# A change to a kernel

A Trainium2 kernel in raw Bass. Each change is traced through the code before it is run; then its result is given, and at the end why.

## The inputs

From the reference program:

~~~python
D_MODEL = 1024
BATCH = 1
SEQ = 256
DEPTH = 2
GRID_W = 64
CTX_LEN = 256
N_MOD = 9
D_FF = 2816
RMS_EPS = 1e-6
NEG_INF = -1e30
ROPE_THETA = 10000.0
N_MIX_GROUPS = 4
GROUP_W = D_MODEL // N_MIX_GROUPS
MIX_W = N_MIX_GROUPS * GROUP_W
MLA_HEADS = 4
MLA_NOPE = 64
MLA_ROPE = 32
MLA_V = GROUP_W // MLA_HEADS
MLA_Q_LORA = 256
MLA_KV_LORA = 128
MLA_QBLK = 128
NAT_HEADS = 4
NAT_HD = GROUP_W // NAT_HEADS
NAT_KR = 8
NAT_KC = 16
GDN_HEADS = 4
GDN_DK = 64
GDN_DV = GROUP_W // GDN_HEADS
GDN_CHUNK = 64
SSM_HEADS = 4
SSM_P = GROUP_W // SSM_HEADS
SSM_GROUPS = 2
SSM_STATE = 128
SSM_CHUNK = 128
CONV_K = 5
MLA_COLS = MLA_Q_LORA + MLA_KV_LORA + MLA_ROPE
NAT_COLS = 3 * GROUP_W
GDN_QK = GDN_HEADS * GDN_DK
GDN_QKV = 2 * GDN_QK + GDN_HEADS * GDN_DV
GDN_COLS = GDN_QKV + GROUP_W + 4 * GDN_HEADS
SSM_XBC = GROUP_W + 2 * SSM_GROUPS * SSM_STATE
SSM_COLS = GROUP_W + SSM_XBC + 2 * SSM_HEADS
IN_COLS = MLA_COLS + NAT_COLS + GDN_COLS + SSM_COLS
~~~

The reference program's inputs, by name, type and shape:

~~~text
x: float32 [1, 256, 1024]
c: float32 [1, 1024]
ctx: float32 [1, 256, 1024]
c_ctx: float32 [1024]
w_mod: float32 [2, 1024, 9216]
b_mod: float32 [2, 9216]
norm_g: float32 [2, 6, 1024]
ffn1_w1: float32 [2, 1024, 2816]
ffn1_w3: float32 [2, 1024, 2816]
ffn1_w2: float32 [2, 2816, 1024]
ffn2_w1: float32 [2, 1024, 2816]
ffn2_w3: float32 [2, 1024, 2816]
ffn2_w2: float32 [2, 2816, 1024]
w_in: float32 [2, 1024, 3256]
w_out: float32 [2, 1024, 1024]
mla_gq: float32 [2, 256]
mla_gkv: float32 [2, 128]
mla_wuq: float32 [2, 256, 384]
mla_wukv: float32 [2, 128, 512]
mla_gout: float32 [2, 256]
nat_rpb: float32 [2, 4, 15, 31]
nat_gout: float32 [2, 256]
gdn_conv_w: float32 [2, 5, 768]
gdn_a_log: float32 [2, 2, 4]
gdn_dt_bias: float32 [2, 2, 4]
gdn_gnorm: float32 [2, 64]
ssm_conv_w: float32 [2, 5, 768]
ssm_conv_b: float32 [2, 768]
ssm_a_log: float32 [2, 2, 4]
ssm_dt_bias: float32 [2, 2, 4]
ssm_d: float32 [2, 4]
ssm_gnorm: float32 [2, 256]
~~~

## The kernel

This version passes the check below. Parts that the changes do not touch are left out, as marked.

~~~python
from contextlib import ExitStack
import numpy as np
import concourse.bass as bass
from concourse import mybir
F32 = mybir.dt.float32
F32R = mybir.dt.float32r
ALU = mybir.AluOpType
ACT = mybir.ActivationFunctionType
AX = mybir.AxisListType.X
P = 128
RING = 4
SLOT = 8 * 272
# ... lines 13 to 16 left out
C_COS, C_SIN, C_ROT, C_PAIR, C_LEV = 960, 1216, 1472, 1504, 1536
# ... lines 18 to 22 left out
C_END = C_SPREAD + 2 * P
def constants(grid_w, window, theta, rope, lat):
# ... lines 25 to 42 left out
    quarter = rope // 4
    freqs = theta ** (-np.arange(quarter, dtype=np.float32) / quarter)
    pos = np.arange(lat)
    for h, p in enumerate((pos // grid_w, pos % grid_w)):
        ang = (p[None, :].astype(np.float32) * freqs[:, None]).astype(np.float32)
        for r in range(2):
            at = 64 + h * 2 * quarter + r * quarter
            c[at:at + quarter, C_COS:C_COS + lat] = np.cos(ang)
            c[at:at + quarter, C_SIN:C_SIN + lat] = np.sin(ang)
# ... lines 52 to 57 left out
    for d in range(2):
        for level, s in enumerate(LEVELS):
            size = 1 << s
            same = (j // (2 * size)) == (i // (2 * size))
            lo, hi = (j // size) % 2 == 0, (i // size) % 2 == 1
            m = same & (lo & hi if d == 0 else ~lo & ~hi)
# ... lines 64 to 66 left out
def trunk(nc, out, consts, x, c, ctx, c_ctx, w_mod, b_mod, norm_g, ffn1_w1, ffn1_w3, ffn1_w2,
# ... lines 68 to 74 left out
    LAT, CTX = x.shape[1], ctx.shape[1]
    T = LAT + CTX
    HALF = CTX
    assert LAT == CTX == 256 and D == 1024 and FF == 2816
    NMOD = w_mod.shape[2] // D
    NH = 4
    ROWS, RW = 4, 64
    NT = T // P
# ... lines 83 to 129 left out
    with es:
# ... lines 131 to 136 left out
        cst = sb("cst", [P, C_END])
# ... lines 138 to 151 left out
        mlaw = sb("mlaw", [P, 2 * 384 + 512])
        ps = [es.enter_context(nc.psum_tensor(f"bank{b}", [P, 512], F32)) for b in range(8)]
        sems = {}
        def sem(name):
            if name not in sems:
                sems[name] = es.enter_context(nc.semaphore(name))
            return sems[name]
        ident = cst[:, C_IDENT:C_IDENT + P]
        ones = cst[:, C_ONES:C_ONES + P]
        flip = cst[:, C_FLIP:C_FLIP + P]
        def tri(d):
            return cst[:, C_TRI + d * P:C_TRI + (d + 1) * P]
        def negmask(d):
            return cst[:, C_NEG + d * P:C_NEG + (d + 1) * P]
        def view(at, *shape, parts=slice(0, P)):
# ... lines 167 to 186 left out
        convT = view(0, 12, T)
# ... lines 188 to 191 left out
        cT = view(11360, 3, T)
# ... lines 193 to 200 left out
        mkT = view(15456, NH, T)
# ... lines 202 to 204 left out
        rope_t = uT[:, 4:6, :].rearrange("p b (h n) -> p (b h) n", h=2)
# ... lines 206 to 208 left out
        AT = view(20576, 2, NT, NH * P)
        LT = view(24672, 2, NT, NH * P)
        lane_a = mlaw[:, 0:1024].rearrange("p (a b) -> p a b", a=32)
        lane_b = view(28768, 32, 32)
        lane_c = view(12384, 32, 32)
        lane_p = mlaw[:, 1024:1280]
# ... lines 215 to 220 left out
        b_tm = view(17504, NT, 256)
        v_tm = convT[:, 4:6, :].rearrange("p b (t n) -> p t b n", t=NT)
        x_tm = convT[:, 6:8, :].rearrange("p b (t n) -> p t b n", t=NT)
# ... lines 224 to 228 left out
        vn_g = view(25696, 2, 256)
        kd_g = view(26208, 2, 256)
        tmp_g = view(26720, 2, 256)
        S_s = view(27232, 2, 256)
# ... lines 233 to 235 left out
        xdc = uT[:, 7, :].rearrange("p (d n) -> p d n", d=2)
# ... lines 237 to 256 left out
            def link(ins):
                count[0] += 1
                ins.then_inc(s, 1)
                eng.wait_ge(s, count[0])
# ... lines 261 to 289 left out
        UNITS += [("fm", 8, b * P, P, ("cT", b)) for b in range(2)]
        UNITS += [("fm", 9, 0, P, ("cT", 2)), ("fm", 9, P - 64, 96, ("krT", 0))]
# ... lines 292 to 305 left out
        KK_BANKS, DECAY_BANKS, MLA_BANKS = ((0, 1), (5, 6)), (2, 7), (3, 4)
# ... lines 307 to 310 left out
        QUERY = [("cin", 0), ("cin", 1), ("cin", 10), ("cin", 11), ("cT", 0), ("cT", 1), ("nqkT", 0), ("nqkT", 1)]
# ... lines 312 to 350 left out
        def quadrants(hs):
            return slice(64 * hs[0], P)
# ... lines 353 to 377 left out
        def _(sp):
# ... lines 379 to 422 left out
            sp.dma_start(cst[:, 0:C_LEV], consts[:, 0:C_LEV]).then_inc(head_in, 16)
            sp.dma_start(cst[:, C_FLIP:C_END], consts[:, C_FLIP:C_END]).then_inc(head_in, 16)
# ... lines 425 to 453 left out
            sp.dma_start(cst[:, C_LEV:C_FLIP], consts[:, C_LEV:C_FLIP]).then_inc(params_in, 16)
# ... lines 455 to 457 left out
            for l in range(LAYERS):
# ... lines 459 to 472 left out
                sp.dma_start(mlaw[:, 0:768].rearrange("p (k n) -> p k n", k=2), rows(mla_wuq[l])
                             ).then_inc(mla_w_in, 16)
                sp.dma_start(mlaw[:, 768:1280], mla_wukv[l]).then_inc(mla_w_in, 16)
# ... lines 476 to 495 left out
        def _(pe):
# ... lines 497 to 514 left out
            def mod_turn(g, bank):
                pe.wait_ge(row_copied, g + 1)
                for b in range(2):
                    turned = pe.matmul(bank[:, 256 + 2 * b:258 + 2 * b], mod_row[:, b * P:(b + 1) * P],
                                       cst[:, C_SEL:C_SEL + 2], start=True, stop=True)
                turned.then_inc(row_turned, 1)
            def mod_product(g, bank, bank_free):
# ... lines 522 to 525 left out
                for k in range(KC):
                    at = slice(32 * (k % 4), 32 * (k % 4) + 32)
# ... lines 528 to 539 left out
            def spread(n, bank, hs):
                pe.wait_ge(inverse_ready, n + 1)
                at = quadrants(hs)
                for i in tiles_of(hs):
                    last = pe.matmul(bank[:, i * P:(i + 1) * P],
                                     cst[at, C_TILE + i:C_TILE + i + 1].to_broadcast([P - at.start, P]),
# ... lines 546 to 589 left out
            def ffn(l, f, hs):
# ... lines 591 to 593 left out
                for part in range(PARTS):
                    g0 = FB * i + HB * part
                    for j, n in enumerate(PIECES[f"up{part}", l, f]):
# ... lines 597 to 602 left out
                        for g, k in order:
                            if fresh and g == 0:
                                wait_low(pe, l, 2 * f, k)
                            ws = slice((g * KC + k) * P, (g * KC + k + 1) * P)
# ... lines 607 to 614 left out
                    for j, n in enumerate(PIECES[f"down{part}", l, f]):
# ... lines 616 to 618 left out
                        for k in range(HB):
                            if j == 0:
                                pe.wait_ge(hl_ready, g0 + k + 1 + GATE_CREDIT)
                            ws = slice(k * P, (k + 1) * P)
# ... lines 623 to 625 left out
            def proj(l):
                def product(n, k):
# ... lines 628 to 632 left out
                    ws = slice(k * pw + c0, k * pw + c0 + w)
# ... lines 634 to 637 left out
                    ts = slice(kind * P, (kind + 1) * P)
                    return split_product(bank[:, 0:w], (uTh[:, k, ts], ul_in[:, k, ts]), w_parts,
# ... lines 640 to 673 left out
            def qk_sums(l):
                pe.wait_ge(sem("qk_squared"), 4 * (l + 1))
                for b in range(4):
                    t0 = first_out(l) if b < 2 else 0
                    last = pe.matmul(ps[4][32 * b:32 * b + 32, t0:T], cst[:, C_PAIR:C_PAIR + 32], qksq[:, b, t0:T],
                                     start=True, stop=True)
                last.then_inc(sem("qk_sums"), 1)
            def qk_spread(l, b):
                t0 = first_out(l) if b < 2 else 0
                at = slice(64 * (b // 2), 64 * (b // 2) + 64)
# ... lines 684 to 686 left out
                pe.matmul(ps[QK_BANKS[b]][:, t0:T], cst[at, C_SPREAD + (b % 2) * P:C_SPREAD + (b % 2 + 1) * P],
                          qk_root[at, t0:T], start=True, stop=True).then_inc(sem("qk_spread"), 1)
            def vx_turn(l, i):
# ... lines 690 to 692 left out
                for t in range(NT):
                    last = pe.transpose(ps[VX_BANKS[i]][:, t * P:(t + 1) * P], convT[:, 4 + i, t * P:(t + 1) * P], ident)
# ... lines 695 to 718 left out
            def c_spread(l):
                pe.wait_ge(sem("c_inverse"), l + 1)
                pe.wait_ge(sem("vx_copied"), 4 * (l + 1))
                for m in range(2):
                    for i in tiles_of(halves(l, m == 0)):
                        at = quadrants(halves(l, m == 0))
                        last = pe.matmul(ps[CSPREAD_BANKS[m]][:, i * P:(i + 1) * P],
                                         cst[at, C_TILE + i:C_TILE + i + 1].to_broadcast([P - at.start, P]),
                                         croot[at, m, :], start=True, stop=True)
                last.then_inc(sem("c_spread"), 1)
            def mla_q(l, h):
                t0 = first_out(l)
                if h >= 2:
                    pe.wait_ge(sem("mla_q_copied"), NH * l + h - 1)
                else:
                    pe.wait_ge(sem("c_normed"), l + 1)
                    pe.wait_ge(mla_w_in, 32 * (l + 1))
                wq = mlaw[:, 0:768].rearrange("p (k n) -> p k n", k=2)
                for k in range(2):
                    last = pe.matmul(ps[MLA_BANKS[h % 2]][0:96, t0:T], wq[:, k, h * 96:(h + 1) * 96], cT[:, k, t0:T],
# ... lines 739 to 752 stand in the diff
                                     cT[:, 2, t * P:(t + 1) * P], wv, start=True, stop=True)
                last.then_inc(sem("mla_v"), 1)
# ... lines 755 to 761 stand in the diff
                    last.then_inc(sem("q_turned"), 1)
                pe.wait_ge(sem("q_rotated"), 2 * l + 1)
                pe.matmul(ps[MLA_BANKS[0]][64:96, 0:LAT], rot, krT[64:96, CTX:T], start=True, stop=True
                          ).then_inc(sem("k_turned"), 1)
            def chunks(l):
                for t in range(NT):
                    w0 = (l * NT + t) * 2
                    if t >= 2:
                        pe.wait_ge(sem("lt_ready"), w0 - 2)
                    elif t == 1:
                        pe.wait_ge(sem("c_normed"), l + 1)
                    for i, blk in enumerate((2,) if state_only(l, t) else (2, 0)):
                        for h in range(NH):
                            at = slice(64 * (h % 2), 64 * (h % 2) + 64)
                            last = pe.matmul(ps[KK_BANKS[t % 2][h % 2]][:, (2 * i + h // 2) * P:(2 * i + h // 2 + 1) * P],
                                             convT[at, 2 + h // 2, t * P:(t + 1) * P],
                                             convT[at, blk + h // 2, t * P:(t + 1) * P], start=True, stop=True)
                    last.then_inc(sem("kk_ready"), 1)
                    for d in range(2):
                        if t:
                            pe.wait_ge(sem("dec_ready"), w0 + d - 1)
                        decays(ps[DECAY_BANKS[d]], t, d, 0).then_inc(sem("gr_ready"), 1)
                    if t == 0:
                        mla_q(l, 0)
                        mla_q(l, 1)
# ... lines 787 to 804 stand in the diff
                    if u >= 2:
                        pe.wait_ge(sem("att_exp"), u0 + u - 1)
                    n = keys(t) * P
                    bank = ps[u % 2]
                    if mx == 0:
                        q, k = mqT[0:96, h, t * P:(t + 1) * P], mkT[0:96, h, 0:n]
                    else:
# ... lines 812 to 817 stand in the diff
                                         skip_group_check=True)
                    last.then_inc(sem("att_scores"), 1)
                def turn(u):
                    _, t, _ = units[u]
                    pe.wait_ge(sem("att_exp"), u0 + u + 1)
                    if u >= 2:
                        pe.wait_ge(sem("att_turned_copied"), u0 + u - 1)
                    for b in range(keys(t)):
                        last = pe.transpose(ps[2 + u % 2][:, b * P:(b + 1) * P],
                                            prob[:, u % 2, b * P:(b + 1) * P], ident)
                    last.then_inc(sem("att_turned"), 1)
                def weigh(u):
                    mx, t, h = units[u]
                    v = (mlav, natv)[mx]
                    pe.wait_ge(sem("att_turned_copied"), u0 + u + 1)
# ... lines 833 to 857 left out
            def kb_turn(l, i):
                if i >= 2:
                    pe.wait_ge(sem("kb_copied"), 4 * l + i - 1)
                for t in range(NT):
                    last = pe.transpose(ps[i % 2][:, t * P:(t + 1) * P],
                                        convT[:, (8, 9, 2, 3)[i], t * P:(t + 1) * P], ident)
                last.then_inc(sem("kb_turned"), 1)
            def level_work(l, slot):
# ... lines 866 to 868 left out
                elif slot < 4:
# ... lines 870 to 892 left out
            def levels(l):
                for t in range(NT):
                    w0 = (l * NT + t) * 2
                    for s in range(NLV):
                        c0 = w0 * NLV + 2 * s
                        for d in range(2):
# ... lines 899 to 903 left out
                            for h in range(NH):
                                hs = slice(h * P, (h + 1) * P)
# ... lines 906 to 910 left out
                        for d in range(2):
# ... lines 912 to 914 left out
                            for h in range(NH):
                                hs = slice(h * P, (h + 1) * P)
# ... lines 917 to 924 left out
            def scan(l):
                for n in range(NT):
                    k = l * NT + n
                    ts = [tile_of(d, n) for d in range(2)]
                    if n:
                        pe.wait_ge(sem("sg_ready"), k)
                        for bank, blk in ((ps[0], 2), (ps[1], 0))[:1 if state_only(l, n) else 2]:
                            for d in range(2):
                                for i in range(2):
                                    last = pe.matmul(bank[:, (2 * d + i) * P:(2 * d + i + 1) * P],
                                                     convT[:, blk + i, ts[d] * P:(ts[d] + 1) * P],
# ... lines 936 to 940 left out
                    if outputs:
                        for d in range(2):
                            tk = slice(ts[d] * P, (ts[d] + 1) * P)
                            for g in range(2):
                                last = pe.matmul(ps[5][:, (2 * d + g) * P:(2 * d + g + 1) * P],
                                                 convT[:, 8 + g, tk], convT[:, 10 + g, tk], start=True, stop=True)
                        last.then_inc(sem("bc_ready"), 1)
                        for d in range(2):
                            decays(ps[6 + d], ts[d], d, 1).then_inc(sem("sgr_ready"), 1)
                    mods = mix_mods(l)[2][n]
                    mod_work(*mods, banks=(4,))
                    pe.wait_ge(sem("r_ready"), k + 1)
                    for d in range(2):
                        for h in range(NH):
                            last = pe.matmul(ps[2][:, d * 256 + h * 64:d * 256 + h * 64 + 64],
                                             UT[:, d, ts[d], h * P:(h + 1) * P],
                                             r_g[:, d, h * 64:(h + 1) * 64], start=True, stop=True)
# ... lines 958 to 964 stand in the diff
                                             sc_s[:, d, h * P:(h + 1) * P], xdt[:, d, h * 64:(h + 1) * 64],
                                             start=True, stop=True)
                    for d in range(2):
# ... lines 968 to 991 stand in the diff
                pe.wait_ge(sem("sg_ready"), NT * (l + 1))
                pe.wait_ge(sem("scan_normed"), l + 1)
                for b, src in enumerate((o_tm, o_tm, y_tm, y_tm)):
                    for t in tiles_of(halves(l, True)):
                        last = pe.transpose(ps[b][:, t * P:(t + 1) * P],
                                            src[:, t, (b % 2) * P:(b % 2 + 1) * P], ident)
                    last.then_inc(sem("scan_feature_major"), 1)
            def out_proj(l, hs):
                t0 = HALF * hs[0]
                for m in range(KC):
                    j, b = divmod(m, 2)
                    split = SPLIT[PIECES["out", l][j]]
                    if b == 0:
                        pe.wait_ge(wl_ready, split + 1)
                    pe.wait_ge(y_copied, y_before(l, 1) + m - 1 + Y_CREDIT)
                    for k in range(KC):
                        if m == 0:
                            wait_low(pe, l, "out", k)
                        ws = slice(k * 256 + b * P, k * 256 + (b + 1) * P)
# ... lines 1011 to 1052 left out
        def _(act):
# ... lines 1054 to 1155 left out
            def ffn(l, f, hs):
                t0 = HALF * hs[0]
                i = 2 * l + f
                for part in range(PARTS):
# ... lines 1160 to 1177 left out
                    for j in range(KC):
                        if j < KC - 1:
                            round_piece(down[j + 1], HB * P)
                        elif part + 1 < PARTS:
# ... lines 1182 to 1186 left out
            def proj(l):
                def convolved(j):
                    for n, unit in enumerate(UNITS):
                        to, b = unit[4]
                        if unit[1] == j and to == "cin":
                            act.wait_ge(conv_done, 12 * l + b + 1)
                            bias = prm[:, l, 180 + b - 6:181 + b - 6] if b >= 6 else 0.0
                            c = convT[:, b, first_of(l, unit[4]):T]
                            A(c, c, ACT.Silu, bias=bias).then_inc(conv_act, 1)
                        elif unit[1] == j and to in ("zgG", "zgS") and not gates_only(l, unit[4]):
# ... lines 1197 to 1199 left out
                for n, (kind, j, c0, w, (to, b)) in enumerate(UNITS):
# ... lines 1201 to 1210 left out
                    elif to == "krT":
                        dst, src = krT[64:96, :], bank[64:96, :]
                    elif to in ("cT", "nqkT"):
                        t0 = first_of(l, (to, b))
                        dst, src = {"cT": cT, "nqkT": nqkT}[to][:, b, t0:T], bank[:, t0:T]
# ... lines 1216 to 1239 left out
            def qk_squares(l):
                for b in range(4):
                    t0 = first_out(l) if b < 2 else 0
                    act.wait_ge(conv_act, 12 * l + b + 1)
                    A(qksq[:, b, t0:T], convT[:, b, t0:T], ACT.Square).then_inc(sem("qk_squared"), 1)
# ... lines 1245 to 1249 left out
            def vx_out(l, i):
                act.wait_ge(sem("vx_turned"), 4 * l + i + 1)
                A(convT[:, 4 + i, :], ps[VX_BANKS[i]][:, :], ACT.Copy).then_inc(sem("vx_copied"), 1)
# ... lines 1253 to 1258 left out
            def c_squares(l):
# ... lines 1260 to 1262 left out
                for b in range(3):
                    a = 0 if b == 2 else t0
                    A(csq[:, b, a:T], cT[:, b, a:T], ACT.Square).then_inc(sem("c_squared"), 1)
# ... lines 1266 to 1275 left out
            def mla_q(l, h):
                t0 = first_out(l)
                act.wait_ge(sem("mla_q"), NH * l + h + 1)
                A(mqT[0:96, h, t0:T], ps[MLA_BANKS[h % 2]][0:96, t0:T], ACT.Copy, scale=MLA_SCALE
                  ).then_inc(sem("mla_q_copied"), 1)
            def mla_v(l, i):
                act.wait_ge(sem("mla_v"), 2 * l + i + 1)
                A(mlav[:, 2 * i:2 * i + 2, :], ps[MLA_BANKS[i]][:, :].rearrange("p (t n) -> p t n", t=2), ACT.Copy
                  ).then_inc(sem("mla_v_copied"), 1)
            def chunks(l):
# ... lines 1286 to 1295 left out
                mla_v(l, 0)
                mla_v(l, 1)
                for t in range(NT):
                    act.wait_ge(sem("lt_ready"), (l * NT + t) * 2 + 2)
                    for q in range(4):
                        o = slice(32 * q, 32 * q + 32)
# ... lines 1302 to 1305 left out
            def attention(l):
                units = att_units(l)
                u0 = ATT_BEFORE[l]
                N = len(units)
# ... lines 1310 to 1331 left out
                for u in range(N + 4):
                    if u < N:
                        exp(u)
                    if 1 <= u <= N:
# ... lines 1336 to 1338 left out
                    if 1 <= u <= N and att_mod(l, u - 1) is not None:
                        mod_column_out(att_mod(l, u - 1), ps[6])
                    if u < N and att_mod(l, u) is not None:
                        mod_row_out(att_mod(l, u), ps[6])
                squares(N - 1)
# ... lines 1344 to 1347 left out
            def level_work(l, slot):
                if slot < 2:
                    for i in (2 * slot, 2 * slot + 1):
                        act.wait_ge(sem("kb_turned"), 4 * l + i + 1)
                        A((b_tm, b_tm, k_tm, k_tm)[i][:, :, (i % 2) * P:(i % 2 + 1) * P],
                          ps[i % 2][:, :].rearrange("p (t n) -> p t n", t=NT), ACT.Copy).then_inc(sem("kb_copied"), 1)
                elif slot < 4:
# ... lines 1355 to 1372 left out
            def levels(l):
                def spread(dst, src, t):
                    for q in range(4):
                        o = slice(32 * q, 32 * q + 32)
# ... lines 1377 to 1463 left out
        def _(dve):
            meet = meeting(dve)
            link = linked(dve, sem("dve_link"))
            V = nc.vector
            TT, STT, TS = V.tensor_tensor, V.scalar_tensor_tensor, V.tensor_scalar
# ... lines 1469 to 1474 left out
            def setup():
                V.memset(epsc[:, 0:1], EPS)
                V.memset(epsc[:, 1:2], EPS * GDN_SCALE ** -2).then_inc(sem("const_set"), 1)
                for n in range(GATE_CREDIT):
                    V.memset(small[:, 52 + n:53 + n], 0.0).then_inc(gated, 1)
                    V.memset(small[:, 54 + n:55 + n], 0.0).then_inc(hl_ready, 1)
                for n in range(Y_CREDIT):
                    V.memset(small[:, 56 + n:57 + n], 0.0).then_inc(y_copied, 1)
# ... lines 1483 to 1496 left out
            def pre_gains(l, j):
# ... lines 1498 to 1502 left out
                V.memset(small[:, 58:59], 0.0).then_inc(mod_ready, 1)
# ... lines 1504 to 1509 left out
            def norm(n, hs):
                dve.wait_ge(rms_ready, n + 1)
                at = quadrants(hs)
                V.reciprocal(inverse[at, :], root[at, :]).then_inc(inverse_ready, 1)
# ... lines 1514 to 1559 left out
            def ffn(l, f, hs):
# ... lines 1561 to 1563 left out
                for part in range(PARTS):
# ... lines 1565 to 1579 left out
                    for j in range(KC):
                        if j < KC - 1:
                            split_rest(down[j + 1], HB * P)
                        elif part + 1 < PARTS:
# ... lines 1584 to 1587 left out
                        if part == 0:
                            V.tensor_copy(y, bank).then_inc(y_copied, 1)
# ... lines 1590 to 1594 left out
            def conv(l):
                dve.wait_ge(pads_zero, l + 1)
                for j in range(len(IN_PIECES)):
                    if j + 1 < len(IN_PIECES):
                        split_in(l, j + 1)
                    for b in [unit[4][1] for unit in UNITS if unit[1] == j and unit[4][0] == "cin"]:
# ... lines 1601 to 1603 left out
                        dst = convT[:, b, :].rearrange("p (s n) -> p s n", s=2)[:, s0:2]
# ... lines 1605 to 1626 left out
            def qk_inverses(l):
                dve.wait_ge(sem("qk_std"), l + 1)
                t0 = first_out(l)
                if t0:
                    V.reciprocal(qk_root[64:128, 0:t0], qk_root[64:128, 0:t0])
                V.reciprocal(qk_root[:, t0:T], qk_root[:, t0:T]).then_inc(sem("qk_inverse"), 1)
            def qk_scale(l):
                for b in range(4):
                    a = first_out(l) if b < 2 else 0
                    dve.wait_ge(sem("qk_spread"), 4 * l + b + 1)
                    TT(convT[:, b, a:T], convT[:, b, a:T], ps[QK_BANKS[b]][:, a:T], ALU.mult
# ... lines 1638 to 1648 left out
            def gate_steps(l):
                dve.wait_ge(sem("gate_exp"), l + 1)
                link(TS(G[3], G[2], 1.0, None, ALU.add))
                V.memset(small[:, 59:60], 0.0).then_inc(sem("gate_w"), 1)
                link(TS(G[5], G[3], -1.0, None, ALU.add))
                link(TT(G[5], G[2], G[5], ALU.subtract))
                link(V.reciprocal(G[6], G[3]))
# ... lines 1656 to 1658 left out
                link(V.reciprocal(G[7][:, :, 0:8], G[7][:, :, 0:8]))
# ... lines 1660 to 1663 left out
            def gate_cumulated(l):
# ... lines 1665 to 1667 left out
                link(V.tensor_copy(G[8], cum))
                TS(G[1], cum, -1.0, None, ALU.mult)
                V.tensor_copy(G[10], tot)
                link(TT(G[9], tot, G[8], ALU.subtract))
                V.memset(small[:, 59:60], 0.0).then_inc(sem("gates_cumulated"), 1)
            def c_inverses(l):
                dve.wait_ge(sem("c_std"), l + 1)
                at = quadrants(halves(l, True))
                V.reciprocal(croot[at, 0, :], croot[at, 0, :])
                V.reciprocal(croot[:, 1, :], croot[:, 1, :]).then_inc(sem("c_inverse"), 1)
            def c_scale(l):
                dve.wait_ge(sem("c_spread"), l + 1)
                for b in range(3):
                    a = first_out(l) if b < 2 else 0
                    last = STT(cT[:, b, a:T], cT[:, b, a:T], prm[:, l, 186 + b:187 + b],
                               ps[CSPREAD_BANKS[b // 2]][:, a:T], ALU.mult, ALU.mult)
# ... lines 1684 to 1690 stand in the diff
                def parity(a, par):
                    return a.rearrange("p (i r n) -> p r i n", r=2, n=P)[:, par]
                decay = dec[:, t % 2, d, :]
                for par in range(0 if state_only(l, t) else 2):
                    TT(parity(AT[:, d, t, :], par), parity(decay, par),
                       ps[KK_BANKS[t % 2][par]][:, 256:512].rearrange("p (i n) -> p i n", i=2), ALU.mult)
                for h in range(NH):
                    hs = slice(h * P, (h + 1) * P)
# ... lines 1699 to 1708 stand in the diff
                       sin.unsqueeze(1).to_broadcast([32, 2, LAT]), ALU.mult).then_inc(sem("q_rotated"), 1)
# ... lines 1710 to 1717 stand in the diff
                link(V.tensor_copy(mkT[lo, :, :], krT[lo, :].unsqueeze(1).to_broadcast([32, NH, T])))
            def mask_bias(l):
                dve.wait_ge(nat_bias_in, 256 * (l + 1))
                nb = uT[:, 0:4, :].rearrange("p b n -> p (b n)").rearrange("p (r n) -> p r n", n=RW)
                mask = cst[:, C_NATM:C_NATM + RW].unsqueeze(1).to_broadcast([P, 2 * NH * ROWS, RW])
                TT(nb, nb, mask, ALU.add).then_inc(sem("bias_masked"), 1)
            def chunks(l):
# ... lines 1725 to 1735 stand in the diff
                V.memset(flat[2], 0.0)
                dve.wait_ge(sem("diag_copied"), NT * (l + 1))
                link(V.transpose(flat[1], flat[0]))
                link(TT(lane_a[:, :, :], lane_b[:, :, :], lane_b[:, ::-1, ::-1], ALU.add))
                link(V.memset(flat[2][:, 0:1024:33], 1.0))
            def lane_product(j):
                n, w = 31 - j, j + 1
                return lane_p[:, 0:n * w].rearrange("p (x c) -> p x c", x=n)
            def lane_first(j):
                n, w = 31 - j, j + 1
                if j:
                    dve.wait_ge(sem("lane_updated"), lane_count[0])
                TT(lane_product(j), wide(lane_a[:, w:32, j], w), lane_c[:, j:j + 1, 0:w].to_broadcast([P, n, w]),
                   ALU.mult).then_inc(sem("lane_multiplied"), 1)
            def lane_second(j):
# ... lines 1751 to 1756 left out
            def lanes_end(l):
                dve.wait_ge(sem("lane_updated"), lane_count[0])
                link(TS(flat[1], flat[2], cst[:, C_DIR:C_DIR + 1], None, ALU.mult))
                link(STT(lane_b[:, :, :], lane_c[:, ::-1, ::-1], cst[:, C_DIR + 1:C_DIR + 2], lane_b[:, :, :],
                         ALU.mult, ALU.add))
                V.transpose(lane_a[:, :, :], lane_b[:, :, :].rearrange("p x c -> p c x"))
                V.transpose(flat[2], flat[1]).then_inc(sem("lanes_turned"), 1)
            def attention(l):
                units = att_units(l)
                u0 = ATT_BEFORE[l]
                N = len(units)
                def top(u):
                    n = keys(units[u][1]) * P
                    dve.wait_ge(sem("att_scores"), u0 + u + 1)
                    V.tensor_reduce(small[:, u % 4:u % 4 + 1], ps[u % 2][:, 0:n], AX, ALU.max, negate=True
                                    ).then_inc(sem("att_max"), 1)
                def scale(u):
                    mx, t, h = units[u]
                    dve.wait_ge(sem("att_exp"), u0 + u + 1)
                    link(V.reciprocal(small[:, 12 + u % 4:13 + u % 4], small[:, 8 + u % 4:9 + u % 4]))
                    dve.wait_ge(sem("att_weighed"), u0 + u + 1)
                    TS(att_o[:, mx, t, h * 64:(h + 1) * 64], ps[4 + u % 2][:, 0:64],
                       small[:, 12 + u % 4:13 + u % 4], None, ALU.mult).then_inc(sem("att_out"), 1)
# ... lines 1780 to 1785 stand in the diff
                        if i == 0 and u < N:
                            top(u)
                        if i == 1 and u >= 2:
                            scale(u - 2)
                        lane_second(j)
                    if u < N and not len(steps):
                        top(u)
                    if u >= 2 and len(steps) < 2:
                        scale(u - 2)
                lanes_end(l)
            def att_norm(l):
                ts = tiles_of(halves(l, True))
                a, n = ts[0], len(ts)
                o = att_o[:, :, a:a + n, :]
                dve.wait_ge(sem("att_std"), l + 1)
                link(V.reciprocal(rst[:, 0:8], std[:, 0:8]))
# ... lines 1802 to 1818 left out
            def scan(l):
                gl = std[:, 32:48].rearrange("p (t d h) -> p t d h", t=NT, d=2)
                link(V.memset(S_g[:, :, :], 0.0))
                for par in range(2):
                    at = slice(64 * par, 64 * par + 64)
                    for n in range(NT):
                        for d in range(2):
                            src = gates[at, 4, tile_of(d, n), d * 8:d * 8 + 4].rearrange("p (h r) -> p h r", r=2)
                            last = V.tensor_copy(gl[at, n, d, :], src[:, :, par])
                link(last)
                for n in range(NT):
                    k = l * NT + n
                    ts = [tile_of(d, n) for d in range(2)]
                    def gate(i, d, kind):
                        return gates[:, i, ts[d], d * 8 + kind * 4:d * 8 + kind * 4 + 4]
# ... lines 1834 to 1839 left out
                    for d in range(2):
                        if n:
                            last = TT(blocks(r_g[:, d, :]), v_tm[:, ts[d]], blocks(tmp_g[:, d, :]), ALU.subtract)
                        else:
                            last = V.tensor_copy(blocks(r_g[:, d, :]), v_tm[:, ts[d]])
                    last.then_inc(sem("r_ready"), 1)
                    outputs, f = not state_only(l, n), outputs_before(l, n)
                    if outputs:
                        dve.wait_ge(sem("bc_ready"), f + 1)
                    for d in range(2 if outputs else 0):
                        dve.wait_ge(sem("sdec_ready"), 2 * f + d + 1)
                        bc = ps[5][:, d * 256:(d + 1) * 256].rearrange("p (g n) -> p g n", g=2)
                        last = TT(sc_s[:, d, :].rearrange("p (g r n) -> p g r n", g=2, r=2),
                                  sdec[:, d, :].rearrange("p (g r n) -> p g r n", g=2, r=2),
                                  bc.unsqueeze(2).to_broadcast([P, 2, 2, P]), ALU.mult)
                    if outputs:
                        last.then_inc(sem("sc_ready"), 1)
                    dve.wait_ge(sem("vn_solved"), k + 1)
                    for d in range(2):
                        last = TT(heads(vn_g[:, d, :]), heads(ps[2][:, d * 256:d * 256 + 256]),
                                  wide(gates[:, 7, ts[d], d * 4:d * 4 + 4], 64), ALU.mult)
# ... lines 1861 to 1867 stand in the diff
                        last = TT(S_s[:, :, :], S_s[:, :, :], st, ALU.add)
                    else:
                        last = V.tensor_copy(S_s[:, :, :], st)
# ... lines 1871 to 1883 stand in the diff
                        for s_own, at in own:
                            last = TT(s_own, s_own, sg[at], ALU.add)
                    else:
                        for s_own, at in own:
                            last = V.tensor_copy(s_own, sg[at])
                    if not outputs:
                        last.then_inc(sem("sg_ready"), 1)
                    else:
                        add_out(n, ts, o_tm, ps[1], ps[3], tmp_g, [gate(2, d, 0) for d in range(2)],
                                sem("sg_ready"))
                t0 = first_out(l) // P
                nt = NT - t0
                o, y, sq_o, sq_y = o_tm[:, t0:NT, :], y_tm[:, t0:NT, :], fin_sq[:, 0, t0:NT, :], fin_sq[:, 1, t0:NT, :]
                for b in range(2):
                    last = TT(sq_y[:, :, b * P:(b + 1) * P].rearrange("p t (h n) -> p t h n", h=2),
# ... lines 1899 to 1906 left out
                V.tensor_reduce(small[:, 32 + NH * t0:48].rearrange("p (t h) -> p t h", t=nt),
                                sq_o.rearrange("p t (h n) -> p t h n", h=NH), AX, ALU.add)
                V.tensor_reduce(small[:, 48 + 2 * t0:56].rearrange("p (t g) -> p t g", t=nt),
# ... lines 1910 to 1912 left out
                link(V.reciprocal(rst[:, 0:24], std[:, 0:24]))
# ... lines 1914 to 1919 left out
            def add_out(n, ts, out_tm, from_state, within, tmp, egc, done):
                for d in range(2):
                    o = slice(d * 256, d * 256 + 256)
                    first = n % 2 == 0
                    dst = out_tm[:, ts[d], :]
# ... lines 1925 to 1931 left out
                    else:
                        last = V.tensor_copy(dst, within[:, o])
                last.then_inc(done, 1)
            def out_proj(l, hs):
# ... lines 1936 to 1943 left out
                for m in range(KC):
# ... lines 1945 to 1948 left out
                    V.tensor_copy(y, ps[Y_BANKS[m % 2]][:, t0:T]).then_inc(y_copied, 1)
# ... lines 1950 to 1970 left out
        def _(pool):
# ... lines 1972 to 2001 left out
            for l in range(LAYERS):
# ... lines 2003 to 2013 left out
                pool.wait_ge(sem("mla_v"), 2 * (l + 1))
# ... lines 2015 to 2020 left out
                for t in range(NT):
# ... lines 2022 to 2025 left out
                    for s in range(NLV):
                        c0 = w0 * NLV + 2 * s
                        for d in range(2):
                            if t or s:
                                pool.wait_ge(sem("p1_ready"), c0 - 2 + d + 1)
                            at = C_LEV + (d * NLV + s) * P
                            G.tensor_tensor(heads(XT[:, d, :]), heads(LT[:, d, t, :]),
                                            cst[:, at:at + P].unsqueeze(1).to_broadcast([P, NH, P]), ALU.mult
                                            ).then_inc(sem("xt_ready"), 1)
                meet()
                for n in range(NT):
                    k = l * NT + n
                    if n:
                        pool.wait_ge(sem("ys_ready"), k)
                    for d in range(2):
                        t = tile_of(d, n)
                        for b in range(2):
                            G.tensor_tensor(xdt[:, d, b * P:(b + 1) * P].rearrange("p (h n) -> p h n", h=2),
                                            x_tm[:, t, b].rearrange("p (h n) -> p h n", h=2),
# ... lines 2045 to 2060 stand in the diff
                postnorm(l, 1, post_halves(l, 1))
                prenorm(l, 2)
            postnorm(LAYERS - 1, 2, post_halves(LAYERS - 1, 2))
_INS = ['x', 'c', 'ctx', 'c_ctx', 'w_mod', 'b_mod', 'norm_g', 'ffn1_w1', 'ffn1_w3', 'ffn1_w2',
        'ffn2_w1', 'ffn2_w3', 'ffn2_w2', 'w_in', 'w_out', 'mla_gq', 'mla_gkv', 'mla_wuq', 'mla_wukv',
        'mla_gout', 'nat_rpb', 'nat_gout', 'gdn_conv_w', 'gdn_a_log', 'gdn_dt_bias', 'gdn_gnorm',
        'ssm_conv_w', 'ssm_conv_b', 'ssm_a_log', 'ssm_dt_bias', 'ssm_d', 'ssm_gnorm']
def kernel(**inputs):
    import concourse.bacc as _bacc
    from concourse.bass_utils import run_bass_kernel_spmd as _run
    nc = _bacc.Bacc("TRN2", target_bir_lowering=False, num_devices=1)
    arrays, args = {}, {}
    for name in _INS:
        a = np.ascontiguousarray(inputs[name])
        arrays[f"in_{name}_dram"] = a
        args[name] = nc.dram_tensor(f"in_{name}_dram", a.shape, mybir.dt.from_np(a.dtype),
                                    kind="ExternalInput").ap()
    consts = constants(grid_w=64, window=16, theta=10000.0, rope=32, lat=inputs['x'].shape[1])
# ... lines 2079 to 2084 left out
~~~

## The check

Each version is built for the chip and then run in the instruction-level simulator with its race detector on. The run must end, and the outputs must be finite and agree with the reference within bounds. A version can fail by a data race, a semaphore race, a deadlock, NaN or inf, wrong values, a read of memory that it has not written, or a refusal by the build. The simulator fills memory that was never written with NaN and refuses most reads of bytes that still belong to an earlier tile.

## Change 1, to the kernel above

~~~diff
--- before.py
+++ after.py
@@ -739,14 +739,16 @@
                                      start=k == 0, stop=k == 1)
                 last.then_inc(sem("mla_q"), 1)
             def mla_k(l, h):
-                if h < 2:
-                    pe.wait_ge(sem("mla_q_copied"), NH * l + h + 3)
+                if h == 0:
+                    pe.wait_ge(sem("q_rotated"), 2 * (l + 1))
+                elif h == 1:
+                    pe.wait_ge(sem("k_rotated"), l + 1)
                 else:
                     pe.wait_ge(sem("mla_k_copied"), NH * l + h - 1)
-                pe.matmul(ps[MLA_BANKS[h % 2]][0:64, :], mlaw[:, 768 + h * P:768 + h * P + 64], cT[:, 2, :],
+                pe.matmul(ps[MLA_BANKS[(h + 1) % 2]][0:64, :], mlaw[:, 768 + h * P:768 + h * P + 64], cT[:, 2, :],
                           start=True, stop=True).then_inc(sem("mla_k"), 1)
             def mla_v(l, i):
-                pe.wait_ge(sem("mla_k_copied"), NH * l + i + 3)
+                pe.wait_ge(sem("mla_k_copied"), NH * l + 4 - i)
                 wv = mlaw[:, 768:1280].rearrange("p (h n) -> p h n", h=NH)[:, :, 64:128]
                 for t in range(2 * i, 2 * i + 2):
                     last = pe.matmul(ps[MLA_BANKS[i]][:, (t % 2) * 256:(t % 2) * 256 + 256],
@@ -755,7 +757,7 @@
             def mla_rotate(l):
                 rot = cst[64:96, C_ROT:C_ROT + 32]
                 for i in range(2):
-                    pe.wait_ge(sem("mla_v_copied"), 2 * l + i + 1)
+                    pe.wait_ge(sem("mla_q_copied"), NH * l + i + 3)
                     for h in range(2 * i, 2 * i + 2):
                         last = pe.matmul(ps[MLA_BANKS[i]][64:96, (h % 2) * LAT:(h % 2 + 1) * LAT], rot,
                                          mqT[64:96, h, CTX:T], start=True, stop=True)
@@ -787,18 +789,15 @@
                     if t == 1:
                         mla_q(l, 2)
                         mla_q(l, 3)
-                        mla_k(l, 0)
-                        mla_k(l, 1)
+                        mla_rotate(l)
                     if t == 2:
-                        mla_k(l, 2)
-                        mla_k(l, 3)
-                        mla_v(l, 0)
-                        mla_v(l, 1)
-                mla_rotate(l)
+                        for h in range(NH):
+                            mla_k(l, h)
+                mla_v(l, 0)
+                mla_v(l, 1)
             def attention(l):
                 units = att_units(l)
                 u0 = ATT_BEFORE[l]
-                pe.wait_ge(sem("bias_masked"), l + 1)
                 pe.wait_ge(sem("lt_ready"), (l + 1) * NT * 2)
                 def scores(u):
                     mx, t, h = units[u]
@@ -812,6 +811,8 @@
                         at = slice(64 * (h % 2), 64 * (h % 2) + 64)
                         q, k = nqkT[at, h // 2, t * P:(t + 1) * P], nqkT[at, 2 + h // 2, 0:n]
                     biased = mx == 1 and t >= 2
+                    if biased:
+                        pe.wait_ge(sem("bias_masked"), l + 1)
                     last = pe.matmul(bank[:, 0:n], q, k, start=True, stop=not biased, skip_group_check=True)
                     if biased:
                         last = pe.matmul(bank[:, CTX:T], flip, natb[:, t - 2, h, :], start=False, stop=True,
@@ -958,7 +959,10 @@
                     last.then_inc(sem("vn_solved"), 1)
                     if outputs:
                         pe.wait_ge(sem("sc_ready"), outputs_before(l, n) + 1)
-                    pe.wait_ge(sem("xd_ready"), k + 1)
+                    if n < NT - 1:
+                        pe.wait_ge(sem("xd_ready"), (NT - 1) * l + n + 1)
+                    else:
+                        pe.wait_ge(sem("xdt_ready"), 4 * (k + 1))
                     for d in range(2 if outputs else 0):
                         for h in range(NH):
                             last = pe.matmul(ps[6][:, d * 256 + h * 64:d * 256 + h * 64 + 64],
@@ -968,24 +972,27 @@
                         for g in range(2):
                             o = slice(d * 256 + g * P, d * 256 + (g + 1) * P)
                             if n and outputs:
-                                pe.matmul(ps[7][:, o], convT[:, 10 + g, ts[d] * P:(ts[d] + 1) * P],
-                                          S_s[:, d, g * P:(g + 1) * P], start=True, stop=True)
-                            last = pe.matmul(ps[5][:, o], b_tm[:, ts[d], g * P:(g + 1) * P],
-                                             xdc[:, d, g * P:(g + 1) * P], start=True, stop=True)
+                                last = pe.matmul(ps[7][:, o], convT[:, 10 + g, ts[d] * P:(ts[d] + 1) * P],
+                                                 S_s[:, d, g * P:(g + 1) * P], start=True, stop=True)
+                            if n < NT - 1:
+                                last = pe.matmul(ps[5][:, o], b_tm[:, ts[d], g * P:(g + 1) * P],
+                                                 xdc[:, d, g * P:(g + 1) * P], start=True, stop=True)
                     last.then_inc(sem("ys_ready"), 1)
                     pe.wait_ge(sem("vn_ready"), k + 1)
-                    pe.wait_ge(sem("kd_ready"), k + 1)
+                    if n < NT - 1:
+                        pe.wait_ge(sem("kd_ready"), (NT - 1) * l + n + 1)
                     pe.wait_ge(mod_copied, mods[1])
                     for d in range(2):
                         for h in range(NH):
                             hs = slice(h * 64, (h + 1) * 64)
                             if outputs:
-                                pe.matmul(ps[3][:, d * 256 + h * 64:d * 256 + h * 64 + 64],
-                                          AT[:, d, ts[d], h * P:(h + 1) * P], vn_g[:, d, hs],
-                                          start=True, stop=True)
+                                last = pe.matmul(ps[3][:, d * 256 + h * 64:d * 256 + h * 64 + 64],
+                                                 AT[:, d, ts[d], h * P:(h + 1) * P], vn_g[:, d, hs],
+                                                 start=True, stop=True)
                             at = 64 * (h % 2)
-                            last = pe.matmul(ps[4][at:at + 64, (2 * d + h // 2) * 64:(2 * d + h // 2 + 1) * 64],
-                                             kd_g[:, d, hs], vn_g[:, d, hs], start=True, stop=True)
+                            if n < NT - 1:
+                                last = pe.matmul(ps[4][at:at + 64, (2 * d + h // 2) * 64:(2 * d + h // 2 + 1) * 64],
+                                                 kd_g[:, d, hs], vn_g[:, d, hs], start=True, stop=True)
                     last.then_inc(sem("og_ready"), 1)
             def scan_out(l):
                 pe.wait_ge(sem("ss_ready"), NT * (l + 1))
@@ -1684,7 +1691,7 @@
                 last.then_inc(sem("c_normed"), 1)
             def mla_k(l, h):
                 dve.wait_ge(sem("mla_k"), NH * l + h + 1)
-                V.tensor_copy(mkT[0:64, h, :], ps[MLA_BANKS[h % 2]][0:64, :]).then_inc(sem("mla_k_copied"), 1)
+                V.tensor_copy(mkT[0:64, h, :], ps[MLA_BANKS[(h + 1) % 2]][0:64, :]).then_inc(sem("mla_k_copied"), 1)
             def chunk(l, t, d):
                 dve.wait_ge(sem("kk_ready"), l * NT + t + 1)
                 dve.wait_ge(sem("dec_ready"), (l * NT + t) * 2 + d + 1)
@@ -1699,10 +1706,9 @@
                     last = STT(LT[:, d, t, hs], decay[:, hs], gates[:, 7, t, d * 4 + h:d * 4 + h + 1],
                                ps[KK_BANKS[t % 2][h % 2]][:, (h // 2) * P:(h // 2 + 1) * P], ALU.mult, ALU.mult)
                 last.then_inc(sem("lt_ready"), 1)
-            def rope(l):
-                lo = slice(64, 96)
-                cos, sin = cst[lo, C_COS:C_COS + LAT], cst[lo, C_SIN:C_SIN + LAT]
-                rt = rope_t[lo]
+            lo = slice(64, 96)
+            cos, sin, rt = cst[lo, C_COS:C_COS + LAT], cst[lo, C_SIN:C_SIN + LAT], rope_t[lo]
+            def rope_q(l):
                 for i in range(2):
                     dve.wait_ge(sem("q_turned"), 2 * l + i + 1)
                     TT(rt[:, 2 * i:2 * i + 2, :], ps[MLA_BANKS[i]][lo, :].rearrange("p (h n) -> p h n", h=2),
@@ -1710,8 +1716,10 @@
                 q = mqT[lo, :, CTX:T]
                 link(TT(q, q, cos.unsqueeze(1).to_broadcast([32, NH, LAT]), ALU.mult))
                 link(TT(q, q, rt, ALU.add))
+            def rope_k(l):
                 dve.wait_ge(sem("k_turned"), l + 1)
-                link(TT(rt[:, 0, :], ps[MLA_BANKS[0]][lo, 0:LAT], sin, ALU.mult))
+                TT(rt[:, 0, :], ps[MLA_BANKS[0]][lo, 0:LAT], sin, ALU.mult).then_inc(sem("k_rotated"), 1)
+                dve.wait_ge(sem("k_rotated"), l + 1)
                 kr = krT[lo, CTX:T]
                 link(TT(kr, kr, cos, ALU.mult))
                 link(TT(kr, kr, rt[:, 0, :], ALU.add))
@@ -1725,11 +1733,15 @@
                 for t in range(NT):
                     for d in range(2):
                         chunk(l, t, d)
-                        if (t, d) in ((1, 0), (2, 0)):
-                            mla_k(l, 2 * t - 2)
-                            mla_k(l, 2 * t - 1)
-                rope(l)
-                mask_bias(l)
+                        if (t, d) == (1, 1):
+                            rope_q(l)
+                        if (t, d) == (2, 0):
+                            rope_k(l)
+                            mla_k(l, 0)
+                            mla_k(l, 1)
+                        if (t, d) == (2, 1):
+                            mla_k(l, 2)
+                            mla_k(l, 3)
             flat = [lane_a.rearrange("p a b -> p (a b)"), lane_b.rearrange("p a b -> p (a b)"),
                     lane_c.rearrange("p a b -> p (a b)")]
             def lanes_begin(l):
@@ -1780,6 +1792,8 @@
                 for u in range(N + 2):
                     if u == 1:
                         lanes_begin(l)
+                    if u == N // 2 - 2:
+                        mask_bias(l)
                     steps = lane_steps(l, u - 1) if 1 <= u <= N else ()
                     for i, j in enumerate(steps):
                         lane_first(j)
@@ -1861,7 +1875,9 @@
                     last.then_inc(sem("vn_ready"), 1)
                     dve.wait_ge(sem("ys_ready"), k + 1)
                     st = ps[5][:, :].rearrange("p (d n) -> p d n", d=2)
-                    if n:
+                    if n == NT - 1:
+                        pass
+                    elif n:
                         for d in range(2):
                             last = TT(heads(S_s[:, d, :]), heads(S_s[:, d, :]), wide(gate(4, d, 1), 64), ALU.mult)
                         link(last)
@@ -1871,13 +1887,16 @@
                     if not outputs:
                         last.then_inc(sem("ss_ready"), 1)
                     else:
-                        link(last)
+                        if n < NT - 1:
+                            link(last)
                         add_out(n, ts, y_tm, ps[7], ps[6], tmp_s, [gate(2, d, 1) for d in range(2)], sem("ss_ready"))
                     dve.wait_ge(sem("og_ready"), k + 1)
                     sg = ps[4][:, 0:256].rearrange("p (d n) -> p d n", d=4)
                     own = [(S_g[64 * r:64 * r + 64, :, 64 * r:64 * r + 64], slice(64 * r, 64 * r + 64))
                            for r in range(2)]
-                    if n:
+                    if n == NT - 1:
+                        pass
+                    elif n:
                         for s_own, at in own:
                             last = TT(s_own, s_own, wide(std[at, 32 + 4 * n:36 + 4 * n], 64), ALU.mult)
                         link(last)
@@ -2045,16 +2064,20 @@
                                             wide(gates[:, 6, t, d * 8 + 4 + 2 * b:d * 8 + 6 + 2 * b], 64), ALU.mult
                                             ).then_inc(sem("xdt_ready"), 1)
                         pool.wait_ge(sem("xdt_ready"), 4 * k + 2 * d + 2)
+                        if n == NT - 1:
+                            continue
                         last = G.tensor_tensor(heads(xdc[:, d, :]), heads(xdt[:, d, :]),
                                                wide(gates[:, 3, t, d * 8 + 4:d * 8 + 8], 64), ALU.mult)
-                    last.then_inc(sem("xd_ready"), 1)
+                    if n < NT - 1:
+                        last.then_inc(sem("xd_ready"), 1)
                     if n:
                         pool.wait_ge(sem("og_ready"), k)
-                    for d in range(2):
+                    for d in range(2 if n < NT - 1 else 0):
                         t = tile_of(d, n)
                         last = G.tensor_tensor(heads(kd_g[:, d, :]), heads(k_tm[:, t, :]),
                                                wide(gates[:, 3, t, d * 8:d * 8 + 4], 64), ALU.mult)
-                    last.then_inc(sem("kd_ready"), 1)
+                    if n < NT - 1:
+                        last.then_inc(sem("kd_ready"), 1)
                 meet()
                 low_rest(l, "out", HALF * post_halves(l, 1)[0], uT, uh, ul)
                 split_first(PIECES["up0", l, 1][0], 2048)
~~~

### Trace

1. Hunks in the diff's order.
 - PE `mla_k`/`mla_v`: new waits; the `mla_k` bank becomes `MLA_BANKS[(h + 1) % 2]`, where `MLA_BANKS` is (3, 4).
 - PE `mla_rotate`: waits `mla_q_copied` instead of `mla_v_copied`.
 - PE `chunks`: rotate moves to t=1, all `mla_k` to t=2, `mla_v` after the loop.
 - PE `attention`: `bias_masked` wait moves from the start into biased scores.
 - PE `scan`: last trip (n=3) drops the ps[5] and ps[4] state products; `xd_ready`/`kd_ready` now count 3 per layer.
 - DVE: `mla_k` bank; `rope` split into `rope_q`/`rope_k` with new semaphore `k_rotated`; calls moved into the loop of `chunks`; `mask_bias` moved into attention at `u == N // 2 - 2`.
 - DVE `scan`: no S_s or S_g update at n=3.
 - Pool: no `xdc`, `kd_g` or their increments at n=3.

2. Banks 3 and 4 for l=0.
 - `mla_q` h=0..3 uses banks 3, 4, 3, 4.
 - Rotate i=0 writes bank 3 after `mla_q_copied` >= 3, which is h=2 out of bank 3. i=1 writes bank 4 after >= 4.
 - The k turn writes bank 3 after `q_rotated` >= 1, which is DVE's read of bank 3.
 - `mla_k` 0 writes bank 4 after `q_rotated` >= 2, DVE's read of bank 4. `mla_k` 1 writes bank 3 after `k_rotated` >= 1, attached to the TT that reads bank 3.
 - `mla_k` 2 (bank 4) waits copy 1 (h=0, bank 4). `mla_k` 3 (bank 3) waits copy 2 (h=1, bank 3).
 - `mla_v` 0 (bank 3) waits copy 4 (h=3). `mla_v` 1 (bank 4) waits copy 3 (h=2).
 Each bank's last reader precedes its next writer. For l=1 every threshold shifts by 4, 2 or 1 as the formulas give. The DVE copy uses the same (h + 1) % 2.

3. Can PE and DVE block each other in `chunks`? PE at t=1 issues kk and decays before rotate, so DVE can finish chunk(1,1) and reach `rope_q`. Rotate needs `mla_q_copied` 4l+4. The old `mla_k(l, 1)` also asked for 4l+4 at t=1, so ACT delivers that without PE's t=2. PE then waits `q_rotated` 2l+1, which comes from the first TT in `rope_q`. At t=2, PE issues kk and both decays before `mla_k` 0; DVE runs chunk(2,0), `rope_k` (k_turned was issued at t=1), then copies 0 and 1. PE's h=2 and h=3 need only those copies. DVE copies 2 and 3 after chunk(2,1), whose products are already issued. `mla_v` after t=3 needs copies 3 and 4. ACT takes `mla_v` after its printed loop position and before the diagonal copies, as before. No cycle appears.

4. Inputs of the earlier rotation. mqT rows 64:96 are written by ACT and covered by `mla_q_copied`. krT is written in ACT's `proj`, ahead of ACT's `mla_q` copies; the Trainium skill's PSUM page says the ScalarE queue is strict FIFO, and the same wait covers krT. In `rope_q` both `q_turned` waits come before mqT is changed in place; in `rope_k`, `k_turned` precedes the change of krT. The write of `rt[:, 0, :]` is followed by an explicit `dve.wait_ge(sem("k_rotated"), l + 1)` and linked steps before it is read. DVE alone increments `k_rotated`, once per layer. Dropping one `link` leaves its counter consistent because it is local.

5. rope_t is uT[:, 4:6], now written during chunks. PE's proj reads of uT precede kk in program order. Other views in uT are left out; the printed ones are natb in blocks 0:4 and xdc in block 7, both disjoint. The remaining aliases are left out, so no verdict is drawn from them.

6. What did the removed wait at the start of attention protect? mkT rows 64:96 and 0:64, and mqT rotation, are DVE writes. Now they all precede chunk(3,1), whose `lt_ready` raises the count to 8(l+1), and PE waits for exactly that. mkT is therefore complete. ACT's reads of banks 3 and 4 in `mla_v` are no longer waited on through `mla_v_copied`. The turn into ps[3] is at u=1, behind `att_exp`, an ACT increment that follows those copies in ACT's FIFO; weigh into ps[4], and its mlav operand, come behind a turn and hence behind the same wait.

7. lane_c is columns 12384 to 13408; cT block 2 starts at 11360 + 1024 = 12384. `mla_v` reads those bytes, and `lanes_begin` memsets them before its `diag_copied` wait. It runs at u=1, after `top(0)`, which waits `att_scores` u0+1; scores(0) follows `mla_v` on PE, where MATMULs complete in program order. lane_a lies over mlaw; ACT's diagonal copies come after its own `mla_v` waits. Both are closed by these waits.

8. Does the late `mask_bias` deadlock? It runs before `top` at N//2-2: 14 if N=32, 6 if N=16. Before it, DVE needs scores only up to N//2-3. Only mx=1 with t >= 2 waits for it. With units ordered mx=0 first, the first biased unit is 24 of 32, or 8 of 16, so no block. `att_units` is left out; another order, such as t-major with N=16, would put a biased unit at 4. The half-point constant fits the mx-major order, but the printed lines do not prove it. The data side is sound: PE waits `bias_masked` before every biased product, and DVE still waits the 256(l+1) DMA count.

9. Scan counts. For n=0,1,2 in l=0, `xd_ready` and `kd_ready` reach 1, 2, 3; PE asks n+1. In l=1 it asks 4, 5, 6 and Pool supplies them. At n=3 PE waits `xdt_ready` 4(k+1): 16, then 32, against four increments per trip. Pool's `continue` comes after both b products. `last` at n=3: the ps[7] product carries `ys_ready` and the ps[3] product `og_ready`, provided outputs hold at n=3; in the last layer the state-only trips are the context ones, so the final trip has outputs. At n=0 ps[5] and ps[4] products supply `last`.

10. DVE at n=3. Without a state update, `last` is not consumed, since `outputs` routes to `add_out`. Is the missing `link` needed for y_tm? The tiles it adds to were written at n=2; the n=3 `r_ready` increment and the `vn_solved` wait come later, so those writes have completed. ps[6] and ps[7] are covered by `ys_ready`. No later reader needs the final S_s or S_g: S_g is reset by memset and S_s is copied at n=0. Whether a left-out line waits on the old `xd_ready`/`kd_ready` totals is not visible.

11. Forecast: bank rotation, semaphore counts and the last-trip skip all close. The riskiest new access is `mla_k` into banks 4 and 3 while DVE reads the rotations, closed by `q_rotated` 2(l+1) and `k_rotated` l+1. Residual risk lies in the left-out unit order and uT aliases. A pass is the likeliest result.

Verdict before the run: it passes the check (chance of passing: 83 in 100).

### Result

The version passed the check. It also gave the right result on a Trainium2 chip.

## Why change 1 passed

A near version deadlocked:

~~~text
DeadlockException: Deadlock detected!
simulate(): machine quiescent with 53 timeline(s) still parked — deadlock:
  core 0 I-13820: parked on SemWait { wait: SyncWait { sync_type: semaphore, id: 167, ant_name: Some("gr_ready"), wait_mode: sem_ge_imm, wait_value: Some(7), wait_reg: None }, receive_overhead_ns: 4 }
  core 0 I-16687: parked on SemWait { wait: SyncWait { sync_type: semaphore, id: 176, ant_name: Some("mla_k"), wait_mode: sem_ge_imm, wait_value: Some(2), wait_reg: None }, receive_overhead_ns: 7 }
[cut]
~~~

From that version to this one:

~~~diff
--- before.py
+++ after.py
@@ -1737,4 +1737,5 @@
                             rope_q(l)
                         if (t, d) == (2, 0):
+                            rope_k(l)
                             mla_k(l, 0)
                             mla_k(l, 1)
@@ -1742,5 +1743,4 @@
                             mla_k(l, 2)
                             mla_k(l, 3)
-                            rope_k(l)
             flat = [lane_a.rearrange("p a b -> p (a b)"), lane_b.rearrange("p a b -> p (a b)"),
                     lane_c.rearrange("p a b -> p (a b)")]
~~~

Most exposed is the bank 3 handover. The k turn lands there, and `mla_k` 1 reuses that bank behind `pe.wait_ge(sem("k_rotated"), l + 1)`. Only DVE's first step in `rope_k` increments that semaphore. So DVE must run `rope_k(l)` before it waits for the product of `mla_k` 1. The passing version does so: at (2, 0) `rope_k(l)` stands ahead of `mla_k(l, 0)` and `mla_k(l, 1)`. Its `k_turned` input is already issued, because PE runs `mla_rotate(l)` at t=1.

The near version had `rope_k(l)` after `mla_k(l, 3)` at (2, 1). With l=0, PE issues `mla_k` 0, raising `mla_k` to 1, and then waits for `k_rotated` >= 1. DVE copies h=0 and waits for `mla_k` >= 2, which is the parked value in the message. Neither side can move.

The parked `gr_ready` 7 fits: two increments per tile give 6 through t=2, and the seventh belongs to t=3, d=0, behind the blocked PE. That wait is likely ACT's; the message does not name the engine. The rule, two in-order queues each waiting on an increment behind the other's wait, comes from the code and the message.

The trace in hindsight. The forecast was right. Step 3 decided it: it ran `rope_k` before copies 0 and 1 on DVE, with `k_turned` already issued at t=1. Step 2 gave the matching bank reason for `k_rotated`. 

Step 8 left the order of `att_units` open, step 5 the other uT aliases, and step 10 possible unseen waits on the old `xd_ready` and `kd_ready` totals. Steps 9 and 10 also leaned on unprinted `state_only` and `tile_of`. The simulator pass shows that none of these deadlocks or races there; the right chip result is separate evidence for the values.

To carry over. When a PE wait is moved onto a new DVE semaphore, check that DVE issues that increment before its own wait for the PE product which the new wait holds back.
